# A change to a kernel

A Trainium2 kernel in raw Bass. Each change is traced through the code before it is run; then its result is given, and at the end why.

## The inputs

From the reference program:

~~~python
D_MODEL = 1024
BATCH = 1
SEQ = 256
DEPTH = 1
CHUNK = 64
Q_BLOCK = 128
HEAD_DIM = 64
D_MIX = D_MODEL
SB_HEADS = 8
SB_WIDTH = SB_HEADS * HEAD_DIM
RW_WIDTH = D_MIX - SB_WIDTH
RW_HEADS = RW_WIDTH // HEAD_DIM
DECAY_LORA = 64
AAA_LORA = 64
GATE_LORA = 128
RW_PROJ = 3 * RW_WIDTH + DECAY_LORA + AAA_LORA + GATE_LORA
PROJ_WIDTH = 3 * SB_WIDTH + RW_PROJ
D_FF = 2816
FFN_HALF = 0.5
RMS_EPS = 1e-6
LNX_EPS = 64e-5
GRID_W = 64
CTX_LEN = 256
EPS = 1e-6
N_HEADS = 8
HEAD_DIM_2 = D_MODEL // 16
QK_W = N_HEADS * 2 * HEAD_DIM_2
V_W = N_HEADS * 2 * HEAD_DIM_2
ATTN_SCALE = HEAD_DIM_2 ** -0.5
ROT_FREQS = HEAD_DIM_2 // 4
ROPE_BASE = 10000.0
LAMBDA_STD = 0.1
F_GROUPS = 4
F_GROUP_DIM = D_MODEL // 8
F_W = F_GROUPS * F_GROUP_DIM
Q_OFF = 0
K_OFF = Q_OFF + QK_W
V_OFF = K_OFF + QK_W
F_OFF = V_OFF + V_W
GA_OFF = F_OFF + F_W
GF_OFF = GA_OFF + D_MODEL
PROJ_W = GF_OFF + D_MODEL
N_GROUPS = 4
EXPERTS_PER_GROUP = 4
N_EXPERTS = N_GROUPS * EXPERTS_PER_GROUP
def setup_inputs(seed=0):
    out = dict(first_inputs(seed))
    for name, value in second_inputs(seed + 1).items():
        if name != "x":
            out[name + "_2"] = value
    return out
def setup_inputs(seed=0):
    import zlib
    import numpy as np
    out = dict(_drawn_inputs(seed))
    spreads = {}
    factors = {'sb_q_norm': 3.624,
     'sb_k_norm': 3.914,
     'rw_w2': 5.597,
     'rw_a0': 3.681,
     'rw_k_k': 4.615,
     'rw_k_a': 3.308,
     'rw_ln_w': 3.91,
     'rw_ln_b': 8.0,
     'norm_ffn2': 3.319,
     'b_mod_2': 3.524,
     'norm1_g_2': 8.0,
     'norm2_g_2': 6.545,
     'lam_q1_2': 64.0,
     'lam_k1_2': 64.0,
     'lam_q2_2': 5.192,
     'lam_k2_2': 4.702,
     'subln_g_2': 8.0,
     'b_router_group_2': 8.0,
     'b_router_expert_2': 8.0,
     'final_g_2': 8.106}
    for name, (base, spread) in spreads.items():
        noise = np.random.default_rng([zlib.crc32(name.encode()), seed]).standard_normal(out[name].shape)
        drawn = base * np.exp(spread * noise) if base else spread * noise
        out[name] = __import__('jax').numpy.asarray(drawn.astype(out[name].dtype))
    for name, factor in factors.items():
        out[name] = (out[name] * factor).astype(out[name].dtype)
    return out
~~~

## The kernel

This version passes the check below. Parts that the changes do not touch are left out, as marked.

~~~python
from contextlib import ExitStack
import numpy as np
import concourse.bass as bass
from concourse import mybir
P = 128
F32 = mybir.dt.float32
F32R = mybir.dt.float32r
U32 = mybir.dt.uint32
ACT = mybir.ActivationFunctionType
ALU = mybir.AluOpType
AX_X = mybir.AxisListType.X
T = 256
# ... lines 13 to 19 left out
NCH = T // CH
# ... lines 21 to 29 left out
HI_RING = 3
# ... lines 31 to 40 left out
def constant_table():
# ... lines 42 to 70 left out
    kn = 2 * np.pi * (np.outer(tok, tok) % T) / T
# ... lines 72 to 106 left out
MATRICES = ["x", "ffn1_gate", "ffn1_up", "ffn1_down", "w_in", "rw_w2", "rw_a2", "rw_g2", "w_out", "ffn2_gate",
            "ffn2_up", "ffn2_down", "ctx_2", "w_mod_2", "w_in_2", "w_attn_out_2", "w_four_out_2", "w_out_2",
            "w_router_group_2", "w_router_expert_2", "w_exp_gate_2", "w_exp_up_2", "w_exp_down_2"]
def build(nc, a, out):
    ctx = ExitStack()
# ... lines 112 to 130 stand in the diff
                         ("route_max", 1), ("route_diff", 1), ("chosen", 1), ("tables", 10), ("rounds", 1)],
        }
        for what, count, tags in (("ss", 2, ("n1", "n2", "n3", "ctx", "n4", "n5", "n6")),
                                  ("root", 2, ("n1", "n2", "n3", "ctx", "n4", "n5", "n6")),
# ... lines 135 to 146 left out
        for group, events in shared.items():
            count = 0
            for name, n in events:
                base[name] = (group, count)
                count += n
        def S(name):
            group = base.get(name, (name, 0))[0]
            if group not in sems:
                sems[group] = ctx.enter_context(nc.semaphore(group))
            return sems[group]
        def W(name, n):
            before = base.get(name, (name, 0))[1]
            return S(name), n + before if before else n
        def sb(name, shape):
            return ctx.enter_context(nc.sbuf_tensor(name, shape, F32))
# ... lines 162 to 171 left out
        arena, arena_r = with_r("arena", [P, 27 * 1024])
        modc = sb("modc", [P, 48])
        small = sb("small", [P, 72])
        ps = ctx.enter_context(nc.psum_tensor("ps", [P, 8, 512], F32))
# ... lines 176 to 178 left out
        def V(name, i=0):
            at, _ = VEC_AT[name]
            return vec[:, at + i:at + i + 1]
# ... lines 182 to 187 left out
        ident, ones, head_mean = C("ident"), C("ones"), C("head_mean")
# ... lines 189 to 192 left out
        def rows(n):
            return slot(n).rearrange("p (k n) -> p k n", k=2)
# ... lines 195 to 212 left out
        def last_first(last, fs):
            if last:
                return [(f, t) for t in range(TT) for f in fs]
            return [(f, t) for f in fs for t in range(TT)]
# ... lines 217 to 219 left out
        N_WIN = N_FFN1 + 3 * FFC
        N_WOUT = N_WIN + 13
        N_FFN2 = N_WOUT + 4
# ... lines 223 to 253 left out
        sig_w, cum, av, w_in_, w_inv, w_ex, g_rw = (tiles(j) for j in (6, 7, 8, 9, 10, 11, 12))
        kk, sq, kf = tiles(13), tiles(14), tiles(15)
        arz = A(16, 4096).rearrange("p (q k c j n) -> p q k c j n", q=2, k=4, c=NCH, j=2)
        b_bar, k_bar, bonus = tiles(20), tiles(21), tiles(22)
        vz = A(0, 2048).rearrange("p (q t n) -> p q t n", q=2, t=TT)
        b_tok = A(13).rearrange("p (t n) -> p t n", t=TT)
        k_tok = A(10).rearrange("p (t n) -> p t n", t=TT)
        ab_t, rb_t, ak_t, rk_t = (A(j).rearrange("p (i n) -> p i n", n=CH) for j in (6, 7, 8, 9))
        q_raw, kn = tiles(23), tiles(24)
        v_sb = A(25).rearrange("p (t n) -> p t n", t=TT)
        qz = A(4, 2048).rearrange("p (q k n) -> p q k n", q=2, k=4)
        sb_e, sb_sp, sb_att = ([A(j, 768).rearrange("p (h n) -> p h n", h=2) for j in js]
                               for js in ((23, 20), (11, 21), (15, 3)))
        mix = [tiles(26), tiles(2)]
# ... lines 268 to 272 left out
        y_rw, y_c, y_n = tiles(15), tiles(24), tiles(4)
        w_end = small[:, 0:16].rearrange("p (k c) -> p k c", k=4)
        ssum, rstd = small[:, 16:18], small[:, 18:20]
        sb_sq_q, sb_sq_k = tiles(14), tiles(3)
# ... lines 277 to 308 left out
        EPS_COL, LNX_COL = C("eps")[:, 0:1], C("eps")[:, 1:2]
        def banks(b0):
            return ps[:, b0:b0 + 2, :].rearrange("p b (f n) -> p (b f) n", f=2)
# ... lines 312 to 320 left out
        def _(sp):
            def load(n, src, it=None, per=0):
                if n >= RING:
                    sp.wait_ge(*W("w_used", at(n - RING + 1, it, per)))
# ... lines 325 to 380 left out
        def _(pool):
            def modulate(tag, places, pairs, first, vectors):
# ... lines 383 to 386 left out
                def chunk(b, it, done, load_next=True):
                    before = 2 * done + b
                    for i, (prod, o) in enumerate(vectors):
                        prod = prod[b]
                        pool.wait_ge(*W("mod_prod_" + tag, it * (2 * n) + (before * n + i + 1)))
                        pool.tensor_tensor(prod[:, 0:4, :], prod[:, 0:4, :], prod[:, 4:8, :], ALU.add).then_inc(
                            S("mod_half_" + tag), 1)
                        pool.wait_ge(*W("mod_half_" + tag, it * (4 * n) + (2 * (before * n + i) + 1)))
                        pool.tensor_tensor(prod[:, 0:2, :], prod[:, 0:2, :], prod[:, 2:4, :], ALU.add).then_inc(
                            S("mod_half_" + tag), 1)
                        pool.wait_ge(*W("mod_half_" + tag, it * (4 * n) + (2 * (before * n + i) + 2)))
                        pool.tensor_tensor(o[:, bass.ds(it * 512 + (done * 512 + b * 256), 256)], prod[:, 0, :],
                                           prod[:, 1, :], ALU.add).then_inc(S("mod_kept_" + tag), 1)
# ... lines 400 to 411 left out
            pool.wait_ge(*W("w_used", N_FFN1 + 3 * FFC))
# ... lines 413 to 417 left out
            pool.wait_ge(*W("gram_b_masked", 8))
# ... lines 419 to 432 left out
            pool.wait_ge(*W("w_used", N_FFN2))
# ... lines 434 to 439 left out
        def _(pe):
            def weight(n, it=None, per=0):
                pe.wait_ge(*W(f"w_in_slot{n % RING}", at(16 * (n // RING + 1), it, 16 * per // RING)))
            def split_weight(n, it=None, per=0):
                pe.wait_ge(*W("w_lo", at(n_split(n) + 1, it, per)))
            def mm(out_, lhsT, rhs, start=True, stop=True, group=False):
                return pe.matmul(out_, lhsT, rhs, start=start, stop=stop, skip_group_check=group)
# ... lines 447 to 462 left out
            def ffn(n0, tag):
                def half(n, bank, it, first=False):
# ... lines 465 to 472 left out
                    m.then_inc(S("w_used"), 1)
                def down(i, it=None):
# ... lines 475 to 477 left out
                    for f, t in last_first(i == FFC - 1, range(2)):
                            for h in range(2):
                                m = mm3(ps[:, 4 + 2 * t + h, :],
                                        [z[:, i % 2, f, t * P:(t + 1) * P] for z in (hid_hi, hid_lo)],
                                        [w[:, f, h * 512:(h + 1) * 512] for w in (hi_rows(n), lo_rows(n))],
                                        start=i == 0 and f == 0, stop=i == FFC - 1 and f == 1, group=True)
                            if i == FFC - 1 and (f, t) == (1, 0):
                                m.then_inc(S("tile_0"), 1)
                    m.then_inc(S("w_used"), 1)
                def chunk(i, it=None):
                    if i >= 2:
                        pe.wait_ge(*W(tag + "_silu", at(i - 1, it, 2)))
                    half(n0 + n_gate(i), 2 * (i % 2), it, i == 0)
                    if i >= 2:
                        pe.wait_ge(*W(tag + "_hidden", at(i - 1, it, 2)))
                    half(n0 + n_up(i), 2 * (i % 2) + 1, it)
# ... lines 494 to 501 left out
                    chunk(i)
                if n0 == N_FFN2:
                    pe.wait_ge(*W("mod_kept_2", 16))
                    pe.wait_ge(*W("f2_hidden", FFC))
# ... lines 506 to 522 stand in the diff
                return m
            pe.wait_ge(*W("ident_in", 16))
            norm_transposes("n1", 4)
            ffn(N_FFN1, "f1")
            pe.wait_ge(*W("mod_kept_1", 16))
# ... lines 528 to 545 left out
            def project(j, token_major=False):
                n = N_WIN + j
                weight(n)
                if j >= 4:
                    pe.wait_ge(*W("win_copied", j - 3))
                for f in range(2):
                    for k in range(KT):
                        if token_major:
                            m = mm(ps[:, j % 4, f * 256:(f + 1) * 256], h_t[:, k, f * P:(f + 1) * P],
                                   cols(n)[:, k, :], start=k == 0, stop=k == KT - 1)
                        else:
                            m = mm(ps[:, j % 4, f * T:(f + 1) * T], cols(n)[:, k, f * P:(f + 1) * P], h_t[:, k, :],
                                   start=k == 0, stop=k == KT - 1)
                m.then_inc(S("w_used"), 1)
            lora_w, lora_a, lora_g = small_w["w2"], small_w["a2"], small_w["g2"]
            def four(b0, f, sem):
                for k in range(4):
                    m = f(ps[:, b0 + k // 2, (k % 2) * T:(k % 2 + 1) * T], k)
                    if k % 2:
                        m.then_inc(S(sem), 1)
            project(0)
            project(1)
# ... lines 568 to 570 left out
            four(4, lambda o, k: mm(o, lora_w[0:64, k * P:(k + 1) * P], t_w[0:64, :]), "lora_w")
            four(6, lambda o, k: mm(o, lora_a[64:128, k * P:(k + 1) * P], x_wa[64:128, :]), "lora_a")
            project(2)
            project(3)
            pe.wait_ge(*W("sig_g", 1))
            pe.wait_ge(*W("sig_w", 4))
            four(4, lambda o, k: mm(o, lora_g[:, k * P:(k + 1) * P], s_g), "lora_g")
            project(4)
            pe.wait_ge(*W("kk_sq", 1))
            pe.wait_ge(*W("sig_a", 4))
            four(6, lambda o, k: mm(o, head_mean, sq[:, k, :]), "kk_ms")
            project(5)
            project(6)
            pe.wait_ge(*W("g_copied", 2))
            pe.wait_ge(*W("bonus_prod", 1))
# ... lines 586 to 615 stand in the diff
                        m = mm(ps[c * CH:(c + 1) * CH, b0 + h // 4, (h % 4) * P:(h % 4 + 1) * P],
                               src[:, h // 2, (2 * t + c) * CH:(2 * t + c + 1) * CH],
                               arz[:, h % 2, h // 2, 2 * t + c, :, :])
                    if h % 4 == 3:
                        m.then_inc(S(sem), 1)
            pe.wait_ge(*W("arz", 4))
            pe.wait_ge(*W("win_copied", 13))
            gram(b_bar, 0, 0, "gram_b")
# ... lines 624 to 629 stand in the diff
                g = p % 2
                if p < 2:
                    pe.wait_ge(*W("gram_b_masked", 4 * (p + 1)))
                else:
                    pe.wait_ge(*W("sb_expo", p - 1))
                for h in range(2):
                    mm(ps[:, 2 * g + h, 0:256], kn[:, p, 0:P], qz[:, h, p, :], group=True)
                    m = mm(ps[:, 2 * g + h, 256:384], kn[:, p, P:T], qz[:, h, p, P:T], start=False, group=True)
                m.then_inc(S("sb_z"), 1)
            def sb_sums(p):
                g = p % 2
                pe.wait_ge(*W("sb_sp", p + 1))
                for h in range(2):
                    sp_ = sb_sp[g][:, h, :]
                    mm(ps[:, 2 * g + h, 0:256], C("neg_tri"), sp_[:, 0:256], start=False, group=True)
                    mm(ps[:, 2 * g + h, 128:256], C("neg_ones"), sp_[:, 256:384], start=False, group=True)
                    m = mm(ps[:, 2 * g + h, 256:384], C("neg_tri"), sp_[:, 256:384], start=False, group=True)
# ... lines 647 to 699 left out
            for c in range(NCH):
# ... lines 701 to 705 left out
                for h in range(8):
                    o = ps[rows_, 0, h * CH:(h + 1) * CH]
                    if c:
                        mm(o, arz[:, h % 2, h // 2, c, 0, :], state[:, c % 2, h // 2, :], stop=False)
# ... lines 710 to 719 left out
                if c < NCH - 1:
                    for h in range(8):
                        o = ps[(h % 2) * HD:(h % 2 + 1) * HD, 4, (h // 2) * HD:(h // 2 + 1) * HD]
                        mm(o, b_tok[:, t, h * HD:(h + 1) * HD], u_z[:, c % 2, h * HD:(h + 1) * HD], stop=False)
                        m = mm(o, k_tok[:, t, h * HD:(h + 1) * HD], vz[:, c % 2, t, h * HD:(h + 1) * HD],
# ... lines 725 to 728 left out
                for h in range(8):
                    o = ps[(h % 2) * HD:(h % 2 + 1) * HD, 2 + c % 2, (h // 2) * CH:(h // 2 + 1) * CH]
                    if c:
                        mm(o, state[:, c % 2, h // 2, :], arz[:, h % 2, h // 2, c, 1, :], stop=False)
                    mm(o, u_z[:, c % 2, h * HD:(h + 1) * HD], rb_t[:, 8 * t + h, :], start=c == 0, stop=False)
# ... lines 734 to 745 stand in the diff
            pe.wait_ge(*W("mod_cols", 3))
            pe.wait_ge(*W("f2_hidden", FFC))
            norm_transposes("ctx", 0, ctx_x)
            def product(j, group, part=slice(0, 2)):
# ... lines 750 to 754 left out
                if group == "v":
# ... lines 756 to 760 left out
                else:
                    for f in range(2):
                        for k in range(KT):
                            if group == "k":
# ... lines 765 to 771 left out
                if part.stop == 2:
                    m.then_inc(S("w_used"), 1)
# ... lines 774 to 794 left out
            mm(ps[:, 1, 0:2], ones, small[:, 34:36]).then_inc(S("lam_sum"), 1)
# ... lines 796 to 843 left out
            for c in range(2):
# ... lines 845 to 851 left out
                m.then_inc(S("w_used"), 1)
            for c in range(4):
# ... lines 854 to 862 left out
                m.then_inc(S("w_used"), 1)
            for c in range(4):
# ... lines 865 to 867 left out
                for f, t in last_first(c == 3, range(2)):
# ... lines 869 to 873 left out
                        if c == 3 and (f, t) == (1, 0):
                            m.then_inc(S("tile_0"), 1)
                m.then_inc(S("w_used"), 1)
# ... lines 877 to 910 left out
            with pe.Fori(0, n_r * (E // 2)) as i:
# ... lines 912 to 921 left out
                for e in range(2):
                    for w in range(2):
                        for c in range(2):
# ... lines 925 to 930 left out
                            m.then_inc(S("w_used"), 1)
# ... lines 932 to 941 left out
                for e in range(2):
                    for c in range(2):
# ... lines 944 to 951 left out
                        m.then_inc(S("w_used"), 1)
# ... lines 953 to 957 left out
        def _(act):
            def f(out_, in_, func, **kw):
                return act.activation(out_, in_, func, **kw)
            def norm(tag):
                for t in range(TT):
# ... lines 963 to 966 left out
                    f(xn[:, t, :], x[:, t, :], ACT.Square, accum_out=ssum[:, t:t + 1]).then_inc(S(tag + "_ss"), 1)
                    act.wait_ge(*W(tag + "_ss", t + 1))
                    f(rstd[:, t:t + 1], ssum[:, t:t + 1], ACT.Sqrt, scale=1.0 / D, bias=EPS_COL).then_inc(
                        S(tag + "_root"), 1)
            def norm_cols(tag, gain, shift=None, b0=0, c=1):
                for k in range(4, 8):
                    act.wait_ge(*W(tag + "_turned", k // 2 + 1))
                    f(hall[:, c, k, :], ps[:, b0 + k // 2, (k % 2) * T:(k % 2 + 1) * T], ACT.Identity,
                      scale=gain(k), bias=shift(k) if shift else 0.0).then_inc(S(tag + "_cols_a"), 1)
# ... lines 976 to 980 left out
            def split(n, it=None, per=0):
                act.wait_ge(*W(f"w_in_slot{n % RING}", at(16 * (n // RING + 1), it, 16 * per // RING)))
                if n >= HI_RING:
                    act.wait_ge(*W("w_used", at(n - HI_RING + 1, it, per)))
                f(hi(n), slot(n), ACT.Copy).then_inc(S("w_hi"), 1)
# ... lines 986 to 997 left out
            for g in range(2):
                first = ROW_AT["b_mod_2"][0] + (2 + 3 * g) * D
                act.dma_start(gate_rows[0:1, g * D:(g + 1) * D], a["rows"][:, first:first + D]).then_inc(
                    S("gate_rows"), 16)
            def ffn(n0, tag):
                def chunk(i, it=None):
                    act.wait_ge(*W("w_used", at(n0 + n_gate(i) + 1, it, 6)))
# ... lines 1005 to 1027 left out
            def copy_out(j):
                act.wait_ge(*W("w_used", N_WIN + j + 1))
# ... lines 1030 to 1040 left out
                f(o, bank, ACT.Copy).then_inc(S("win_copied"), 1)
# ... lines 1042 to 1046 left out
            for k in range(4):
                act.wait_ge(*W("lora_w", k // 2 + 1))
                f(sig_w[:, k, :], ps[:, 4 + k // 2, (k % 2) * T:(k % 2 + 1) * T], ACT.Sigmoid,
                  bias=V("rw_w0", k)).then_inc(S("sig_w"), 1)
            for k in range(4):
                act.wait_ge(*W("lora_a", k // 2 + 1))
                f(av[:, k, :], ps[:, 6 + k // 2, (k % 2) * T:(k % 2 + 1) * T], ACT.Sigmoid,
                  bias=V("rw_a0", k)).then_inc(S("sig_a"), 1)
# ... lines 1055 to 1065 left out
            f(sq, kk, ACT.Square).then_inc(S("kk_sq"), 1)
            for h in range(2):
                act.wait_ge(*W("lora_g", h + 1))
                f(g_rw[:, 2 * h:2 * h + 2, :], ps[:, 4 + h, :].rearrange("p (f n) -> p f n", f=2),
                  ACT.Copy).then_inc(S("g_copied"), 1)
            copy_out(4)
            act.wait_ge(*W("kk_ms", 2))
            f(sq, banks(6), ACT.Sqrt, scale=float(HD)).then_inc(S("kk_norm"), 1)
            copy_out(5)
            copy_out(6)
# ... lines 1076 to 1100 stand in the diff
                act.wait_ge(*W("sb_z", p + 1))
                if p == 0:
                    act.wait_ge(*W("gram_k", 4))
                if p >= 2:
# ... lines 1105 to 1109 left out
                f(sb_e[g], sb_e[g], ACT.Ln, bias=1.0).then_inc(S("sb_ln"), 1)
# ... lines 1111 to 1120 left out
            for j in range(2):
                act.wait_ge(*W("sb_o", 2 * j + 2))
                f(sq[:, 2 * j:2 * j + 2, :], ps[:, 4 + j, :].rearrange("p (f n) -> p f n", f=2),
                  ACT.Square).then_inc(S("sbo_sq"), 1)
            act.wait_ge(*W("sbo_ms", 2))
            f(kn, banks(6), ACT.Sqrt, bias=EPS_COL).then_inc(S("sbo_root"), 1)
# ... lines 1127 to 1136 left out
            for c in range(NCH):
# ... lines 1138 to 1141 left out
                act.wait_ge(*W("rec_y", c + 1))
                f(y_rw[:, :, c * CH:(c + 1) * CH], ps[:, 2 + c % 2, 0:256].rearrange("p (k n) -> p k n", k=4),
                  ACT.Copy).then_inc(S("y_kept"), 1)
            for j in range(2):
# ... lines 1146 to 1152 stand in the diff
                split(N_FFN2 + n)
            norm("n3")
            norm_cols_hi("n3", lambda k: V("norm_ffn2", k))
            for t in range(TT):
                act.wait_ge(*W(f"ctx_in{t}", 16))
                f(A(23 + t), ctx_x[:, t, :], ACT.Square, accum_out=small[:, 22 + t:23 + t]).then_inc(S("ctx_ss"), 1)
                act.wait_ge(*W("ctx_ss", t + 1))
                f(small[:, 24 + t:25 + t], small[:, 22 + t:23 + t], ACT.Sqrt, scale=1.0 / D,
                  bias=EPS_COL).then_inc(S("ctx_root"), 1)
            ffn(N_FFN2, "f2")
# ... lines 1163 to 1168 left out
            split(N_WIN2)
# ... lines 1170 to 1172 left out
            split(N_WIN2 + 1)
            norm("n4")
            split(N_WIN2 + 2)
# ... lines 1176 to 1178 left out
            for j in range(22):
                act.wait_ge(*W("w_used", N_WIN2 + j + 1))
# ... lines 1181 to 1188 left out
                elif j < 12:
                    f(v_all[:, :, (j - 8) * 256:(j - 7) * 256], banks(b0), ACT.Copy).then_inc(S("w2_copied"), 1)
# ... lines 1191 to 1198 left out
            def attend(h):
                for t in range(TT):
# ... lines 1201 to 1204 left out
                    for i in range(2):
                        f(probs[n % 4][:, i, :], ps[:, 4 + 2 * t + i, :], ACT.Exp, scale=HD ** -0.5,
                          bias=small[:, 28 + 2 * t + i:29 + 2 * t + i],
                          accum_out=small[:, 36 + 2 * (n % 4) + i:37 + 2 * (n % 4) + i]).then_inc(S("att_p"), 1)
            def keep_head(h):
# ... lines 1210 to 1212 left out
                f(heads_sq[:, h, :], heads[:, h, :], ACT.Square).then_inc(S("heads_sq"), 1)
            attend(0)
            act.wait_ge(*W("lam_sum", 1))
            f(small[:, 32:34], ps[:, 1, 0:2], ACT.Exp).then_inc(S("lam_exp"), 1)
# ... lines 1217 to 1232 left out
            act.dma_start(row_f, a["rows"][:, 0:1044]).then_inc(S("route_in"), 16)
            split(N_FO)
            for j in range(4):
                act.wait_ge(*W("heads_ss", j + 1))
                f(heads_rms[:, 2 * j:2 * j + 2, :], halves(4 + j), ACT.Sqrt, scale=1.0 / P,
                  bias=EPS_COL).then_inc(S("heads_root"), 1)
# ... lines 1239 to 1276 left out
            with act.Fori(0, n_r * (E // 2)) as i:
                act.wait_ge(*W("gathered", i * 2 + 3))
                for k in range(4, 8):
                    f(h_sel[:, k, :], ps[:, 1, (k - 4) * P:(k - 3) * P], ACT.Identity, scale=mod(3, k),
                      bias=mod(2, k)).then_inc(S("h_sel_a"), 1)
                for e in range(2):
                    half = slice(e * SLOTS, (e + 1) * SLOTS)
                    act.wait_ge(*W("w_used", i * 12 + (N_EXP + 4 * e + 2)))
# ... lines 1285 to 1287 left out
                act.wait_ge(*W("w_used", i * 12 + (N_EXP + 12)))
                f(y_e[:, 0:512], ps[:, 2, :], ACT.Copy).then_inc(S("y_kept_a"), 1)
            for t in range(TT):
                act.wait_ge(*W("x5_done", 2 * (t + 1)))
                f(gated[:, t, :], x[:, t, :], ACT.Square, accum_out=ssum[:, t:t + 1]).then_inc(S("n6_ss"), 1)
                act.wait_ge(*W("n6_ss", t + 1))
                f(rstd[:, t:t + 1], ssum[:, t:t + 1], ACT.Sqrt, scale=1.0 / D, bias=EPS_COL).then_inc(
                    S("n6_root"), 1)
        @block.vector
        def _(v):
            steps = [0]
            def link(ins):
                steps[0] += 1
                ins.then_inc(S("v_step"), 1)
                v.wait_ge(*W("v_step", steps[0]))
            stt, ts, tt = v.scalar_tensor_tensor, v.tensor_scalar, v.tensor_tensor
            def norm_rows(tag):
                for t in range(TT):
                    v.wait_ge(*W(tag + "_root", t + 1))
                    link(v.reciprocal(rstd[:, t:t + 1], rstd[:, t:t + 1]))
                    ts(xn[:, t, :], x[:, t, :], rstd[:, t:t + 1], None, ALU.mult).then_inc(
                        S(tag + "_scaled"), 1)
            def split(n, it=None, per=0):
                v.wait_ge(*W("w_hi", at(n_split(n) + 1, it, per)))
                tt(lo(n), slot(n), hi(n), ALU.subtract).then_inc(S("w_lo"), 1)
            def norm_cols_lo(tag, gain):
                for k in range(KT):
                    v.wait_ge(*W(tag + "_hi", (k // 2 + 1) * 2))
                    stt(h_lo[:, k, :], ps[:, 4 + k // 2, (k % 2) * T:(k % 2 + 1) * T], gain(k), h_hi[:, k, :],
                        ALU.mult, ALU.subtract).then_inc(S(tag + "_lo"), 1)
# ... lines 1318 to 1327 left out
            def add_rows(tag, used, scale):
                tile_0_of = {"x1_done": 1, "x2_done": 2, "x3_done": 3}
                for t in range(TT):
                    v.wait_ge(*(W("w_used", used) if t else W("tile_0", tile_0_of[tag])))
                    for h in range(2):
                        s = slice(h * 512, (h + 1) * 512)
                        stt(x[:, t, s], ps[:, 4 + 2 * t + h, :], scale, x[:, t, s], ALU.mult, ALU.add).then_inc(
# ... lines 1335 to 1351 left out
            def ffn(n0, tag):
                def chunk(i, it=None):
# ... lines 1354 to 1356 left out
                    v.wait_ge(*W("w_used", at(n0 + n_up(i) + 1, it, 6)))
                    v.wait_ge(*W(tag + "_silu", at(i + 1, it, 2)))
                    if i >= 2:
                        v.wait_ge(*W("w_used", at(n0 + n_down(i - 2) + 1, it, 6)))
# ... lines 1361 to 1367 left out
                    tt(h_low, h, h_high, ALU.subtract).then_inc(S(tag + "_hidden"), 1)
# ... lines 1369 to 1386 left out
            def mod_columns(pieces):
                for j, bias, gain in pieces:
# ... lines 1389 to 1392 left out
                    stt(c_, c_, 1.0, vec[:, g0:g0 + 8], ALU.add, ALU.mult).then_inc(S("mod_cols"), 1)
# ... lines 1394 to 1401 left out
            def shift(j):
                v.wait_ge(*W("win_copied", j + 1))
# ... lines 1404 to 1418 left out
            v.tensor_tensor_scan(cum.rearrange("p k n -> p (k n)"), r_scan, sig_w.rearrange("p k n -> p (k n)"),
                                 0.0, ALU.mult, ALU.add).then_inc(S("cum"), 1)
            v.wait_ge(*W("cum", 1))
            tt(sig_w, cum, sig_w, ALU.subtract).then_inc(S("cum"), 1)
            shift(2)
            v.wait_ge(*W("shifted", 3))
            for k in range(4):
                ts(kk[:, k, :], xk[:, k, :], V("rw_k_k", k), None, ALU.mult).then_inc(S("kk_raw"), 1)
# ... lines 1427 to 1430 left out
            link(stt(kf, kf, 1.0, xk, ALU.add, ALU.mult))
# ... lines 1432 to 1434 left out
            for k in range(4):
                m = stt(bonus[:, k, :], xr[:, k, :], V("rw_r_k", k), kf[:, k, :], ALU.mult, ALU.mult)
            m.then_inc(S("bonus_prod"), 1)
            v.wait_ge(*W("kk_norm", 1))
            link(ts(sq, sq, 1e-12, None, ALU.max))
            link(v.reciprocal(sq, sq))
            stt(kk, kk, 1.0, sq, ALU.mult, ALU.mult).then_inc(S("kk_unit"), 1)
            v.wait_ge(*W("kk_unit", 1))
# ... lines 1443 to 1447 left out
            v.wait_ge(*W("g_copied", 2))
            for j, src, scale, w in ((0, kk, "neg_half", w_ex), (1, xr, "half", w_in_)):
                for q in range(2):
                    stt(arz[:, q, :, :, j, :].rearrange("p k c n -> p (k c) n"), chunks(src),
                        C(scale)[:, q:q + 1], chunks(w), ALU.mult, ALU.mult).then_inc(S("arz"), 1)
            shift(5)
            shift(6)
# ... lines 1455 to 1471 stand in the diff
            v.wait_ge(*W("w_end", 1))
            for sem, ab, rb, b0 in (("gram_b", ab_t, rb_t, 0), ("gram_k", ak_t, rk_t, 4)):
                for j in range(4):
                    v.wait_ge(*W(sem, j + 1))
# ... lines 1476 to 1480 left out
            def sb_softplus(p):
                g = p % 2
                v.wait_ge(*W("sb_ln", p + 1))
                link(stt(sb_sp[g], ps[:, 2 * g:2 * g + 2, 0:384], 0.0, sb_e[g], ALU.max, ALU.add))
                tt(sb_sp[g], sb_sp[g], both("causal"), ALU.mult).then_inc(S("sb_sp"), 1)
            def sb_exponent(p):
# ... lines 1487 to 1490 left out
                stt(sb_att[g], ps[:, 2 * g:2 * g + 2, 0:384], 0.0, both("causal_add"), ALU.min,
                    ALU.add).then_inc(S("sb_expo"), 1)
# ... lines 1493 to 1503 left out
            for level in range(6):
                for t in range(TT):
                    i = 2 * level + t
                    s8 = slice(8 * t, 8 * t + 8)
                    if level < 5:
                        v.wait_ge(*W("inv_t", i + 1))
                        tt(inv_t[:, s8, :], inv_t[:, s8, :], ps[:, 2, :].rearrange("p (i n) -> p i n", n=CH),
                           ALU.add).then_inc(S("t_added"), 1)
                    v.wait_ge(*W("inv_tt", i + 1))
                    tt(inv_tt[:, s8, :], inv_tt[:, s8, :], ps[:, 3, :].rearrange("p (i n) -> p i n", n=CH),
                       ALU.add).then_inc(S("tt_added"), 1)
            for c in range(NCH):
# ... lines 1516 to 1519 left out
                if c < NCH - 1:
                    v.wait_ge(*W("rec_state", c + 1))
                    sums = ps[:, 4, 0:256].rearrange("p (k n) -> p k n", k=4)
                    if c:
                        v.wait_ge(*W("rec_y", c))
                        link(tt(state_sum, sums, state[:, c % 2, :, :], ALU.add))
                        sums = state_sum
                    tt(state[:, (c + 1) % 2, :, :], sums, w_end[:, :, c].unsqueeze(2).broadcast_to([P, 4, HD]),
                       ALU.mult).then_inc(S("state"), 1)
# ... lines 1529 to 1544 stand in the diff
            norm_cols_lo("n3", lambda k: V("norm_ffn2", k))
            for t in range(TT):
                v.wait_ge(*W("ctx_root", t + 1))
                link(v.reciprocal(small[:, 24 + t:25 + t], small[:, 24 + t:25 + t]))
                ts(ctx_x[:, t, :], ctx_x[:, t, :], small[:, 24 + t:25 + t], None, ALU.mult).then_inc(
                    S("ctx_scaled"), 1)
            ffn(N_FFN2, "f2")
            v.wait_ge(*W("mod_sums", 2))
            mod_columns([(0, 0, "norm1_g_2"), (2, 0, "norm1_g_2")])
            split(N_WIN2)
            add_rows("x3_done", N_FFN2 + 3 * FFC, 0.5)
# ... lines 1556 to 1558 left out
            tt(small[:, 34:36], vec[:, l0:l0 + 2], vec[:, l0 + 2:l0 + 4], ALU.mult).then_inc(S("lam_prod"), 1)
            ts(small[:, 44:45], V("subln_g_2"), 1.0 - LAM_INIT, None, ALU.mult).then_inc(S("head_gain"), 1)
            v.wait_ge(*W("mod_cols", 3))
            def low(c, tag):
                v.wait_ge(*W(tag + "_high", 1))
                tt(both_lo[:, c], hall[:, c], both_hi[:, c], ALU.subtract).then_inc(S(tag + "_lo"), 1)
            norm_cols("ctx", lambda k: mod(5, k), lambda k: mod(4, k), 0, 0)
            low(0, "ctx")
            split(N_WIN2 + 1)
# ... lines 1568 to 1573 left out
            for j in range(8):
# ... lines 1575 to 1582 left out
                if j < 4:
                    tt(k_all[:, 2 * j:2 * j + 2, T:2 * T], rope_raw[g], rope_sh[g], ALU.add).then_inc(
# ... lines 1585 to 1597 left out
            def row_max(n):
# ... lines 1599 to 1602 left out
                ts(small[:, 28 + 2 * t:30 + 2 * t], mx, -HD ** -0.5, None, ALU.mult).then_inc(S("att_max"), 1)
            def combine(n):
# ... lines 1605 to 1608 left out
                tt(s_[:, 1:2], s_[:, 1:2], small[:, 45:46], ALU.mult).then_inc(S("att_r"), 1)
# ... lines 1610 to 1614 left out
                stt(o, probs[n % 4][:, 1, :], s_[:, 1:2], o, ALU.mult, ALU.add).then_inc(S("att_a"), 1)
# ... lines 1616 to 1625 left out
            def invert(j):
                v.wait_ge(*W("heads_root", j + 1))
                hr = heads_rms[:, 2 * j:2 * j + 2, :]
                v.reciprocal(hr, hr).then_inc(S("heads_inv"), 1)
            def four_rest(g):
                v.wait_ge(*W("four_hi", g + 1))
                tt(four_lo[:, 2 * g:2 * g + 2, :], four_t[:, 2 * g:2 * g + 2, :], four_hi[:, 2 * g:2 * g + 2, :],
                   ALU.subtract).then_inc(S("four_lo"), 1)
# ... lines 1634 to 1641 left out
            for j in range(2):
# ... lines 1643 to 1646 left out
                stt(ho, ho, small[:, 44:45], heads_rms[:, s4, :], ALU.mult, ALU.mult).then_inc(S("heads_normed"), 1)
# ... lines 1648 to 1650 left out
                tt(heads_lo[:, s4, :], ho, heads_hi[:, s4, :], ALU.subtract).then_inc(S("heads_lo"), 1)
            v.wait_ge(*W("gates_sig", 2))
            for c in range(2):
                v.wait_ge(*W("w_used", N_FO + c + 1))
                tt(y_mix[:, 4 * c:4 * c + 4, :], gf[:, 4 * c:4 * c + 4, :], banks(2 * c), ALU.mult).then_inc(
# ... lines 1656 to 1658 left out
            for c in range(4):
# ... lines 1660 to 1662 left out
                v.wait_ge(*W("w_used", N_AO + c + 1))
                link(tt(ga[:, s2, :], ga[:, s2, :], ps[:, 4 + c, :].rearrange("p (f n) -> p f n", f=2), ALU.mult))
                tt(y_mix[:, s2, :], y_mix[:, s2, :], ga[:, s2, :], ALU.add).then_inc(S("y_mix"), 1)
                split(N_O2 + c)
                v.wait_ge(*W("y_mix_hi", c + 1))
                tt(y_mix_lo[:, s2, :], y_mix[:, s2, :], y_mix_hi[:, s2, :], ALU.subtract).then_inc(
                    S("y_mix_lo"), 1)
            def add_gated(tag, gate, b0, used=None):
                for t in range(TT):
                    v.wait_ge(*(W("moe_sum", t + 1) if used is None else W("w_used", used) if t else
                                W("tile_0", 4)))
                    for h in range(2):
                        s = slice(h * 512, (h + 1) * 512)
                        link(tt(gated[:, t, s], ps[:, b0 + 2 * t + h, :], gb[:, gate, s], ALU.mult))
                        tt(x[:, t, s], x[:, t, s], gated[:, t, s], ALU.add).then_inc(S(tag), 1)
# ... lines 1678 to 1698 left out
            tt(r4(6), r4(0), b4(r1(2)), ALU.subtract).then_inc(S("route_max"), 1)
# ... lines 1700 to 1710 left out
            tt(r1(8), r1(15), r1(12), ALU.subtract).then_inc(S("route_diff"), 1)
            tt(rt(4), rt(13), rt(16), ALU.add).then_inc(S("chosen"), 1)
# ... lines 1713 to 1727 left out
            for r in range(4):
                tab = lambda m: m[:, 32 * r:32 * r + 32].rearrange("p (e t) -> p e t", t=TT)
                ts(tab(pos_tab), turned(rt(20)), -float(SLOTS * r), None, ALU.add).then_inc(S("tables"), 1)
                v.tensor_copy(tab(gate_tab), turned(rt(19))).then_inc(S("tables"), 1)
            ts(pos_tab[:, 128:132], C("iota")[:, 0:4], 0.0, None, ALU.mult).then_inc(S("tables"), 1)
            ts(gate_tab[:, 128:132], C("iota")[:, 0:4], 0.0, None, ALU.mult).then_inc(S("tables"), 1)
# ... lines 1734 to 1791 left out
~~~

## The check

Each version is built for the chip and then run in the instruction-level simulator with its race detector on. The run must end, and the outputs must be finite and agree with the reference within bounds. A version can fail by a data race, a semaphore race, a deadlock, NaN or inf, wrong values, a read of memory that it has not written, or a refusal by the build. The simulator fills memory that was never written with NaN and refuses most reads of bytes that still belong to an earlier tile.

## Change 1, to the kernel above

~~~diff
--- before.py
+++ after.py
@@ -112,19 +112,19 @@
     with ctx:
         shared = {
             "act_mix": [("tanh_w", 1), ("sig_g", 1), ("sig_w", 4), ("sig_a", 4), ("decays", 3), ("w_end", 1),
-                        ("kk_sq", 1), ("g_copied", 2), ("kk_norm", 1), ("q_sq", 1), ("b_tok", 2), ("k_sq", 1),
-                        ("q_root", 1), ("k_tok", 2), ("k_root", 1)],
+                        ("kk_sq", 1), ("g_copied", 2), ("kk_norm", 1), ("q_sq", 1), ("q_root", 1), ("k_sq", 1),
+                        ("b_tok", 2), ("k_root", 1), ("k_tok", 2)],
             "act_rms": [("sbo_sq", 2), ("sbo_root", 1), ("y_sq", 2), ("y_root", 1)],
             "act_tail": [("dft_mid", 4), ("gates_sig", 2), ("heads_hi", 2), ("y_mix_hi", 4),
                          ("route_exp", 2)],
             "pe_mix": [("lora_w", 2), ("lora_a", 2), ("lora_g", 2), ("kk_ms", 2), ("bonus_sum", 2),
-                       ("v_turned", 2), ("b_turned", 2), ("k_turned", 2), ("q_ms", 2), ("k_ms", 2),
+                       ("q_ms", 2), ("v_turned", 2), ("b_turned", 2), ("k_ms", 2), ("k_turned", 2),
                        ("gram_b", 4), ("gram_k", 4)],
             "pe_rms": [("sbo_ms", 2), ("y_mean", 2), ("y_var", 2)],
             "pe_tail": [("heads_ss", 4), ("dft_1", 4), ("dft_2", 2), ("logits", 1), ("places", 1), ("moe_sum", 2),
                         ("final_gain", 1)],
                         "dve_mix": [("cum", 2), ("kk_raw", 4), ("bonus_prod", 1), ("kk_unit", 1), ("b_bar", 1), ("k_bar", 1),
-                        ("arz", 4), ("bonus_v", 1), ("v_tok", 4), ("qz", 2), ("kn", 1), ("gram_b_masked", 8),
+                        ("arz", 4), ("bonus_v", 1), ("qz", 2), ("v_tok", 4), ("kn", 1), ("gram_b_masked", 8),
                         ("gram_k_masked", 8)],
             "dve_out": [("sb_out", 4), ("y_centred", 2), ("rw_out", 1)],
             "dve_tail": [("lam_prod", 1), ("head_gain", 1), ("y_four", 2), ("y_mix", 4),
@@ -506,17 +506,17 @@
                     mod_columns(0, mod_acc_2)
                     mod_columns(32, ctx_acc).then_inc(S("mod_sums"), 1)
                 down(FFC - 1)
-            def out_rows(n0, lhs):
-                for c in range(4):
-                    weight(n0 + c)
-                    for f, t in last_first(c == 3, range(2)):
-                            for h in range(2):
-                                m = mm(ps[:, 4 + 2 * t + h, :], lhs(2 * c + f)[:, t * P:(t + 1) * P],
-                                       rows(n0 + c)[:, f, h * 512:(h + 1) * 512],
-                                       start=c == 0 and f == 0, stop=c == 3 and f == 1, group=True)
-                            if c == 3 and (f, t) == (1, 0):
-                                m.then_inc(S("tile_0"), 1)
-                    m.then_inc(S("w_used"), 1)
+            def out_rows(n0, c):
+                weight(n0 + c)
+                for f, t in last_first(c == 3, range(2)):
+                    lhs = mix[c // 2][:, 2 * (c % 2) + f, :]
+                    for h in range(2):
+                        m = mm(ps[:, 4 + 2 * t + h, :], lhs[:, t * P:(t + 1) * P],
+                               rows(n0 + c)[:, f, h * 512:(h + 1) * 512],
+                               start=c == 0 and f == 0, stop=c == 3 and f == 1, group=True)
+                    if c == 3 and (f, t) == (1, 0):
+                        m.then_inc(S("tile_0"), 1)
+                m.then_inc(S("w_used"), 1)
             def mod_columns(at_, sums):
                 for k in range(16):
                     m = mm(ps[:, 0, at_ + k:at_ + k + 1], sums[:, k * P:(k + 1) * P], ones[:, 0:1])
@@ -586,30 +586,30 @@
             four(4, lambda o, k: mm(o, head_mean, bonus[:, k, :]), "bonus_sum")
             project(7)
             project(8)
+            project(9)
             def by_token(src, b0, sem):
                 for t in range(TT):
                     for k in range(4):
                         m = pe.transpose(ps[:, b0 + t, k * P:(k + 1) * P], src[:, k, t * P:(t + 1) * P], ident)
                     m.then_inc(S(sem), 1)
+            pe.wait_ge(*W("bonus_v", 1))
+            pe.wait_ge(*W("q_sq", 1))
+            four(4, lambda o, k: mm(o, head_mean, sb_sq_q[:, k, :]), "q_ms")
             pe.wait_ge(*W("kk_norm", 1))
             pe.wait_ge(*W("shifted", 7))
             by_token(xv, 6, "v_turned")
-            project(9)
-            pe.wait_ge(*W("bonus_v", 1))
+            project(10)
+            pe.wait_ge(*W("q_root", 1))
             pe.wait_ge(*W("b_bar", 1))
             by_token(b_bar, 4, "b_turned")
-            project(10)
+            project(11, True)
             pe.wait_ge(*W("v_tok", 4))
+            pe.wait_ge(*W("k_sq", 1))
+            four(6, lambda o, k: mm(o, head_mean, sb_sq_k[:, k, :]), "k_ms")
+            project(12, True)
+            pe.wait_ge(*W("k_root", 1))
             pe.wait_ge(*W("k_bar", 1))
             by_token(k_bar, 6, "k_turned")
-            project(11, True)
-            project(12, True)
-            pe.wait_ge(*W("b_tok", 2))
-            pe.wait_ge(*W("q_sq", 1))
-            four(4, lambda o, k: mm(o, head_mean, sb_sq_q[:, k, :]), "q_ms")
-            pe.wait_ge(*W("k_tok", 2))
-            pe.wait_ge(*W("k_sq", 1))
-            four(6, lambda o, k: mm(o, head_mean, sb_sq_k[:, k, :]), "k_ms")
             def gram(src, t, b0, sem):
                 for h in range(8):
                     for c in range(2):
@@ -624,6 +624,8 @@
             gram(b_bar, 1, 2, "gram_b")
             pe.wait_ge(*W("qz", 2))
             pe.wait_ge(*W("kn", 1))
+            pe.wait_ge(*W("k_tok", 2))
+            pe.wait_ge(*W("b_tok", 2))
             gram(k_bar, 0, 4, "gram_k")
             gram(k_bar, 1, 6, "gram_k")
             def sb_scores(p):
@@ -734,12 +736,14 @@
                     m = mm(o, vz[:, c % 2, t, h * HD:(h + 1) * HD], rk_t[:, 8 * t + h, :], start=False)
                 m.then_inc(S("rec_y"), 1)
             pe.wait_ge(*W("y_kept", 4))
-            four(4, lambda o, k: mm(o, head_mean, y_rw[:, k, :]), "y_mean")
+            four(0, lambda o, k: mm(o, head_mean, y_rw[:, k, :]), "y_mean")
+            out_rows(N_WOUT, 0)
             pe.wait_ge(*W("y_sq", 2))
-            four(6, lambda o, k: mm(o, head_mean, sq[:, k, :]), "y_var")
+            four(2, lambda o, k: mm(o, head_mean, sq[:, k, :]), "y_var")
+            out_rows(N_WOUT, 1)
             pe.wait_ge(*W("rw_out", 1))
-            pe.wait_ge(*W("y_centred", 2))
-            out_rows(N_WOUT, lambda k: mix[k // 4][:, k % 4, :])
+            out_rows(N_WOUT, 2)
+            out_rows(N_WOUT, 3)
             norm_transposes("n3", 4)
             ffn(N_FFN2, "f2")
             pe.wait_ge(*W("ctx_scaled", 2))
@@ -1076,25 +1080,25 @@
             copy_out(7)
             copy_out(8)
             act.wait_ge(*W("win_copied", 9))
-            act.wait_ge(*W("bonus_v", 1))
+            act.wait_ge(*W("kk_unit", 1))
             f(sb_sq_q, q_raw, ACT.Square).then_inc(S("q_sq"), 1)
             copy_out(9)
+            act.wait_ge(*W("q_ms", 2))
+            f(sb_sq_q, banks(4), ACT.Sqrt, bias=EPS_COL).then_inc(S("q_root"), 1)
             copy_out(10)
+            act.wait_ge(*W("win_copied", 11))
+            f(sb_sq_k, kn, ACT.Square).then_inc(S("k_sq"), 1)
             for t in range(TT):
                 act.wait_ge(*W("b_turned", t + 1))
                 f(b_tok[:, t, :], ps[:, 4 + t, :], ACT.Copy).then_inc(S("b_tok"), 1)
-            act.wait_ge(*W("win_copied", 11))
-            f(sb_sq_k, kn, ACT.Square).then_inc(S("k_sq"), 1)
             copy_out(11)
+            act.wait_ge(*W("k_ms", 2))
+            f(sb_sq_k, banks(6), ACT.Sqrt, bias=EPS_COL).then_inc(S("k_root"), 1)
             copy_out(12)
-            act.wait_ge(*W("q_ms", 2))
-            f(sb_sq_q, banks(4), ACT.Sqrt, bias=EPS_COL).then_inc(S("q_root"), 1)
             act.wait_ge(*W("arz", 4))
             for t in range(TT):
                 act.wait_ge(*W("k_turned", t + 1))
                 f(k_tok[:, t, :], ps[:, 6 + t, :], ACT.Copy).then_inc(S("k_tok"), 1)
-            act.wait_ge(*W("k_ms", 2))
-            f(sb_sq_k, banks(6), ACT.Sqrt, bias=EPS_COL).then_inc(S("k_root"), 1)
             def sb_log(p):
                 g = p % 2
                 z = ps[:, 2 * g:2 * g + 2, 0:384]
@@ -1146,7 +1150,7 @@
                 act.wait_ge(*W("y_centred", j + 1))
                 f(sq[:, 2 * j:2 * j + 2, :], y_c[:, 2 * j:2 * j + 2, :], ACT.Square).then_inc(S("y_sq"), 1)
             act.wait_ge(*W("y_var", 2))
-            f(y_n, banks(6), ACT.Sqrt, bias=LNX_COL).then_inc(S("y_root"), 1)
+            f(y_n, banks(2), ACT.Sqrt, bias=LNX_COL).then_inc(S("y_root"), 1)
             for t in range(TT):
                 act.dma_start(ctx_x[:, t, :], a["ctx_2"][t * P:(t + 1) * P, :]).then_inc(S(f"ctx_in{t}"), 16)
             for n in range(HI_RING):
@@ -1455,17 +1459,17 @@
             v.wait_ge(*W("bonus_sum", 2))
             v.wait_ge(*W("shifted", 7))
             stt(bonus, banks(4), float(HD), xv, ALU.mult, ALU.mult).then_inc(S("bonus_v"), 1)
+            v.wait_ge(*W("q_root", 1))
+            link(v.reciprocal(sb_sq_q, sb_sq_q))
+            for q in range(2):
+                stt(qz[:, q, :, :], q_raw, small[:, 20 + q:21 + q], sb_sq_q, ALU.mult, ALU.mult).then_inc(
+                    S("qz"), 1)
             v.wait_ge(*W("arz", 4))
             for t in range(TT):
                 v.wait_ge(*W("v_turned", t + 1))
                 for q in range(2):
                     ts(vz[:, q, t, :], ps[:, 6 + t, :], C("half")[:, q:q + 1], None, ALU.mult).then_inc(
                         S("v_tok"), 1)
-            v.wait_ge(*W("q_root", 1))
-            link(v.reciprocal(sb_sq_q, sb_sq_q))
-            for q in range(2):
-                stt(qz[:, q, :, :], q_raw, small[:, 20 + q:21 + q], sb_sq_q, ALU.mult, ALU.mult).then_inc(
-                    S("qz"), 1)
             v.wait_ge(*W("k_root", 1))
             link(v.reciprocal(sb_sq_k, sb_sq_k))
             stt(kn, kn, V("sb_k_norm"), sb_sq_k, ALU.mult, ALU.mult).then_inc(S("kn"), 1)
@@ -1529,16 +1533,18 @@
             for j in range(2):
                 v.wait_ge(*W("y_mean", j + 1))
                 tt(y_c[:, 2 * j:2 * j + 2, :], y_rw[:, 2 * j:2 * j + 2, :],
-                   ps[:, 4 + j, :].rearrange("p (f n) -> p f n", f=2), ALU.subtract).then_inc(S("y_centred"), 1)
+                   ps[:, j, :].rearrange("p (f n) -> p f n", f=2), ALU.subtract).then_inc(S("y_centred"), 1)
+            for k in range(4):
+                m = ts(bonus[:, k, :], bonus[:, k, :], V("rw_ln_b", k), None, ALU.add)
+                stt(y_rw[:, k, :], y_c[:, k, :], V("rw_ln_w", k), g_rw[:, k, :], ALU.mult, ALU.mult)
+            link(m)
+            link(tt(bonus, bonus, g_rw, ALU.mult))
+            split(N_FFN2)
             v.wait_ge(*W("y_root", 1))
             link(v.reciprocal(y_n, y_n))
-            link(tt(y_n, y_c, y_n, ALU.mult))
-            for k in range(4):
-                m = ts(y_n[:, k, :], y_n[:, k, :], V("rw_ln_w", k), V("rw_ln_b", k), ALU.mult, ALU.add)
-            link(m)
-            link(tt(y_n, y_n, bonus, ALU.add))
-            tt(mix[1], y_n, g_rw, ALU.mult).then_inc(S("rw_out"), 1)
-            for n in range(HI_RING):
+            link(tt(y_n, y_rw, y_n, ALU.mult))
+            tt(mix[1], y_n, bonus, ALU.add).then_inc(S("rw_out"), 1)
+            for n in range(1, HI_RING):
                 split(N_FFN2 + n)
             add_rows("x2_done", N_WOUT + 4, 1.0)
             norm_rows("n3")
~~~

### Trace

1. Hunks in order.
- The shared tables reorder counts in `act_mix`, `pe_mix` and `dve_mix`.
- `out_rows` handles one chunk `c` per call and reads `mix[c // 2]`.
- The PE middle section moves `q_ms`, `k_ms`, the transposes and `project(9)` to `project(12)`. The `k_tok` and `b_tok` waits move to before `gram(k_bar, ...)`.
- The PE tail puts `y_mean` in banks 0-1 and `y_var` in banks 2-3, with `out_rows` 0 and 1 between them. The `y_centred` wait goes.
- ACT: `q_sq` waits on `kk_unit`, and `q_root` and `k_root` come earlier. `y_n` reads `banks(2)`.
- DVE: `qz` moves before `v_tok`. The tail reads bank `j`, folds gains into `y_rw` and `bonus`, and does `split(N_FFN2)` before the `y_root` wait.

2. Do the tables match the issue order? ACT issues q_sq, q_root, k_sq, b_tok twice, k_root, k_tok twice, as in the table. PE issues bonus_sum, q_ms, v_turned, b_turned, k_ms, k_turned, then the grams, also as in the table. DVE issues bonus_v, qz 2, v_tok 4, kn, again as listed. Each base is therefore the count incremented by the same engine before it, and no wait can be met by a wrong increment.

3. Can the middle section lock? `project(9)` waits for `win_copied` 6, which needs nothing later. PE then waits on `bonus_v`, whose DVE waits are `bonus_sum` 2 and `shifted` 7, both upstream. `q_sq` needs `win_copied` 9 and `kk_unit`, and `kk_norm` precedes it on ACT. `q_ms` feeds `q_root`, and ACT's `copy_out(9)` before it needs only `project(9)`, issued earlier. `v_turned` and `project(10)` follow. `copy_out(10)`, `k_sq` and `b_tok` need PE up to `b_turned`, which needs `q_root`, already issued. `project(11)` waits for `win_copied` 8 and `project(12)` for 9. `k_ms` needs `v_tok` 4 and `k_sq`, then `k_root`, then `k_turned`. No cycle appears.

4. Banks in that section. `q_ms` writes banks 4-5 after `bonus_v` has read them. `b_turned` reuses them after `q_root` read them. `v_turned` takes 6-7 after `kk_norm`, `k_ms` takes them after `v_tok` 4, and `k_turned` after `k_root`. The `gram(k_bar, ...)` calls write 4-7 after the `k_tok` and `b_tok` waits. All are ordered.

5. Does `q_sq` overwrite live data? `sb_sq_q` is `tiles(14)`, the same slot as `sq`. The last printed reader of `sq` is the `kk_unit` instruction, and ACT waits for it. `qz` occupies slots 4-5 and is now written before `v_turned` has necessarily read `xv`. The placement of `xv` is left out. `vz` in slots 0-1 is written for t=0 while the t=1 transposes may still read, so `xv` is not there, but slots 4-5 cannot be excluded from the printed lines. This stays open and is given no weight.

6. Does `out_rows` cover the same product? For c=0, f=0 the old index k=0 is `mix[0][:, 0]`. For c=1, f=1, k=3 is `mix[0][:, 3]`. For c=3, f=1, k=7 is `mix[1][:, 3]`. All agree with the new expression. `start` holds only for c=0, f=0, once per bank 4+2t+h, and the intervening `y_var` matmuls write banks 2-3, so they clear no bits of banks 4-7. `tile_0` rises once, at c=3.

7. Tail banks. `y_mean` enters 0-1 after `y_kept` 4. Bank 0's last recurrence use feeds the `u_z` that `rec_y` 4 consumed. `y_var` enters 2-3 after ACT's copies, which `y_kept` 4 covers. Bank 4's last state sum was read before the final state that PE used. The PE wait proving `mix[0]` is complete is not printed. `sb_out` comes first in `dve_out`, and its writer lies in left-out DVE lines before or inside the recurrence.

8. Does the early `split(N_FFN2)` lock? DVE waits on `w_hi`. ACT's split waits `w_used` at N_FFN2-3+1 = N_WOUT+2, reached after `out_rows` 1, which no longer needs `rw_out`. ACT's preceding `y_root` needs `y_var`, issued before `out_rows` 1. The hi part therefore arrives without DVE passing `rw_out`. The SP loads are partly unseen, but nothing printed closes a cycle.

9. The DVE tail, instruction by instruction. j=0 waits `y_mean` 1 and writes `y_c[:, 0:2]`, incrementing `y_centred`. j=1 waits `y_mean` 2 and writes `y_c[:, 2:4]`. Then k=0 issues `m = ts(bonus[:, 0, :], ...)`, and directly after it `stt(y_rw[:, 0, :], y_c[:, 0, :], V("rw_ln_w", 0), g_rw[:, 0, :], ...)`. Which wait orders that read of `y_c` after its write?

10. `y_centred` is incremented by DVE, but DVE does not wait on it. The `y_mean` 2 wait is met by PE matmuls over `y_rw`, whose completion says nothing about the j=0 subtraction, and no later wait stands before the stt. The first `link(m)` comes after all four stt instructions. Trip k=2 reads `y_c[:, 2]` from j=1, again with no wait. The trip at k=3 is the same.

11. Was it ordered before? The old first DVE reader was `link(tt(y_n, y_c, y_n, ALU.mult))`, behind the `y_root` wait. `y_root` follows `y_var`, then `y_sq`, and ACT's `y_sq` waits on `y_centred`. That chain ordered it, and the change moves the read in front of the chain.

12. Does queue order on the Vector engine close it? The Trainium skill's Vector engine page says the drain between ops does not make a same-engine read-after-write safe, and that a semaphore orders it. It measured one intervening op as enough on silicon, but that is not a semaphore ordering for a detector. This kernel's own style agrees: `v.wait_ge(*W("cum", 1))` and `v.wait_ge(*W("kk_unit", 1))` follow DVE's own writes, and `link` exists for this purpose.

13. The remaining tail accesses. `link(m)` is attached to the ts of k=3, so `tt(bonus, bonus, g_rw)` reads finished `bonus`. Its own link, after the stt instructions, comes before `y_rw` is read. Overwriting `y_rw` comes after PE's reads, by `y_mean` 2. Algebra: (y_c·w·g)/root + (bonus + b)·g equals the old result, so the values are right if the order holds.

14. Weighing. The unordered `y_c` read at step 10 exists on every schedule, since no wait that covers the write stands between writer and reader. The `qz` slots and the `mix[0]` wait are only possible concerns. The forecast is that the race detector reports a read of `y_c` by the new `stt` into `y_rw` against the `y_c` subtraction.

Verdict before the run: it fails with a data race (chance of passing: 8 in 100).

### Result

The version failed with a data race.

~~~text
RaceCondition: Single-core race (core 0)
READ(arena) without proper synchronization with prior op WRITE(arena) which is DVE instruction #343, but this READ is only synchronized with DVE instructions through #342.
Prior Instruction I-7744 : DVE TensorTensor wait:S[pe_rms]>=3 out=[dt.float32@arena_set+24576:[[27648, 128], [1, 512]]] in=[dt.float32@arena_set+15360:[[27648, 128], [1, 512]], dt.float32@ps_set:[[4096, 128], [1, 512]]] op=AluOpType.subtract  update:S[dve_out]++1
Current Instruction I-7748 : DVE TensorScalarPtr out=[dt.float32@arena_set+15360:[[27648, 128], [1, 256]]] in=[dt.float32@arena_set+24576:[[27648, 128], [1, 256]], dt.float32@vec_set+80:[[157, 128], [1, 1]], dt.float32@arena_set+12288:[[27648, 128], [1, 256]]] op0=AluOpType.mult reverse0=False op1=AluOpType.mult reverse1=False apply_transpose=False is_tensor_scalar_addr=False is_scalar_tensor_tensor=True is_tensor_tensor_scan=False negate_second_output=False 
~~~

## Trying a fix

Steps 9, 10 and 14 found this. I-7744, DVE #343, is the j=0 subtraction into `y_c` at 24576; I-7748, the k=0 `stt`, reads it synchronized only through #342. A `y_centred` wait for both halves before the loop supplies the order for all four trips.

~~~diff
--- before.py
+++ after.py
@@ -1535,4 +1535,5 @@
                 tt(y_c[:, 2 * j:2 * j + 2, :], y_rw[:, 2 * j:2 * j + 2, :],
                    ps[:, j, :].rearrange("p (f n) -> p f n", f=2), ALU.subtract).then_inc(S("y_centred"), 1)
+            v.wait_ge(*W("y_centred", 2))
             for k in range(4):
                 m = ts(bonus[:, k, :], bonus[:, k, :], V("rw_ln_b", k), None, ALU.add)
~~~

The wait becomes `dve_out` at least 6: four `sb_out` counts and both subtractions, all issued earlier, so it cannot lock on anything later. It also orders the overwriting of `y_rw` after the subtractions read it. What remains is a later fault hidden by the first, chiefly the earlier hi and lo split of `N_FFN2`, whose placement is left out, or the unprinted order of `mix[0]`. Both seem less likely than a pass. Chance of passing: 86 in 100.

The patched version passed the check.

The pass shows that the check finds no fault once the `y_centred` wait is in, and that the early split of `N_FFN2` stands in it; the patched version was not run on a chip. The patch cures the fault. It orders a little more than it must: the `ts` on `bonus` and the k=0 and k=1 reads now wait for both halves. That both `y_centred` counts follow four earlier `sb_out` counts rests on left-out lines.

## Why change 1 failed

The deciding rule is the one that the message applies: a DVE read of a DVE result counts as ordered only by a wait that covers the write or an explicit drain between the two, not by queue order. The Trainium skill's Vector engine page likewise says that the drain alone does not make a same-engine read-after-write safe. Before the change, the first DVE reader of `y_c` stood behind `y_root`, which follows `y_var`, `y_sq` and ACT's wait on `y_centred`, so another engine's chain supplied the order.

On a chip, at least one DVE op (the `ts` on `bonus`) stands between each subtraction and its reader. The skill page measured that one intervening op removes the stale read, so likely only the checker objects; not run.

The trace in hindsight. The trace's forecast was right, by the right cause. Steps 9 and 10 decided it, and step 11 finds the order that was lost. Step 1 is inexact: `out_rows` 0 stands between `y_mean` and `y_var`, but `out_rows` 1 follows `y_var`. The recounted values hold: `win_copied` 6, 8 and 9 for `project(9)`, `project(11)` and `project(12)`, and N_WOUT+2 for the split. Step 5's `xv` doubt and the bank, `mix[0]` and load claims of steps 7 and 8 rested partly on left-out lines. The patched version keeps the early `qz`, the tail banks, the dropped PE wait and the early `split(N_FFN2)`, and it passed, so the simulator raises nothing against them together; none was tested alone.

To carry over. When a change makes a DVE op read a DVE result earlier, as regrouped algebra does here, check whether the old order came through another engine's wait that the new read now precedes. Look for a wait before the new read that covers the write: on the producer's own semaphore, on that of a later op of the same engine, or through another engine's chain.
